# A change to a kernel

A Trainium2 kernel in raw Bass. Each change is traced through the code before it is run; then its result is given, and at the end why.

## The inputs

From the reference program:

~~~python
D_MODEL = 2048
BATCH = 1
SEQ = 256
DEPTH = 1
DILATED_GROUPS = ((128, 1), (512, 4), (2048, 16))
N_ATTN_GROUPS = len(DILATED_GROUPS)
HEADS_PER_GROUP = 4
HEAD_DIM = 128
N_ATTN_HEADS = N_ATTN_GROUPS * HEADS_PER_GROUP
QKV_W = N_ATTN_HEADS * HEAD_DIM
ATTN_OUT = HEADS_PER_GROUP * HEAD_DIM
REL_BUCKETS = 32
REL_MAX_DIST = 2048
D_INNER = 2 * D_MODEL
SSM_HEAD_DIM = 64
SSM_HEADS = D_INNER // SSM_HEAD_DIM
SSM_GROUPS = 8
HEADS_PER_SSM_GROUP = SSM_HEADS // SSM_GROUPS
D_STATE = 128
CONV_K = 4
CHUNK = 128
CONV_DIM = D_INNER + 2 * SSM_GROUPS * D_STATE
D_FF = ((8 * D_MODEL // 3 + 255) // 256) * 256
SPLITS = (QKV_W, QKV_W, QKV_W, D_INNER, CONV_DIM, SSM_HEADS, D_MODEL, D_MODEL)
N_IN = sum(SPLITS)
EPS = 1e-6
BRANCH_WIDTH = D_MODEL // 2
N_BRANCH = 3
PLE_DIM = 256
NORM_EPS = 1e-6
LRU_BLOCK = 64
LRU_BLOCKS = BRANCH_WIDTH // LRU_BLOCK
CONV_WIDTH = 4
LRU_C = 8.0
NSA_HEADS = BRANCH_WIDTH // HEAD_DIM
NSA_KV_HEADS = 2
CMP_BLOCK = 32
CMP_STRIDE = 16
def setup_inputs(seed=0):
    out = dict(first_inputs(seed))
    for name, value in second_inputs(seed + 1).items():
        if name != "x":
            out[name + "_2"] = value
    return out
def setup_inputs(seed=0):
    import zlib
    import numpy as np
    out = dict(_drawn_inputs(seed))
    spreads = {}
    factors = {'b_mod': 3.621,
     'conv_b': 8.0,
     'd_skip': 4.404,
     'ssm_norm_w': 3.161,
     'conv_b_2': 2.744,
     'lru_ba_2': 52.161,
     'lru_bx_2': 22.084,
     'cmp_pos_2': 8.0,
     'nsa_q_gain_2': 8.0,
     'nsa_k_gain_2': 8.0,
     'fox_q_gain_2': 8.0,
     'fox_k_gain_2': 8.0}
    for name, (base, spread) in spreads.items():
        noise = np.random.default_rng([zlib.crc32(name.encode()), seed]).standard_normal(out[name].shape)
        drawn = base * np.exp(spread * noise) if base else spread * noise
        out[name] = jnp.asarray(drawn.astype(out[name].dtype))
    for name, factor in factors.items():
        out[name] = (out[name] * factor).astype(out[name].dtype)
    return out
~~~

## The kernel

This version passes the check below. Parts that the changes do not touch are left out, as marked.

~~~python
from contextlib import ExitStack
import numpy as np
import concourse.bass as bass
from concourse import mybir
F32 = mybir.dt.float32
F32R = mybir.dt.float32r
ALU = mybir.AluOpType
ACT = mybir.ActivationFunctionType
AX = mybir.AxisListType
P = 128
S = 256
D = 2048
DT = D // P
# ... lines 14 to 28 left out
C0, E0 = {}, {}
_c = _e = 0
for _n, _k, _r in PHASES:
    C0[_n], E0[_n] = _c, _e
# ... lines 33 to 49 left out
def one(i):
    return slice(i, i + 1)
# ... lines 52 to 55 left out
def first_and_second_block(nc, w16, w11, wm, cst_d, onehot, xt, pt, wab, cw2, out):
    ctx = ExitStack()
    with ctx:
        BASE = 16512
        CSTB = BASE + 98304
        W = CSTB + 9216
        def sb(name, shape, offset, dt=F32):
            return nc.alloc_sbuf_tensor_at(name, shape, dt, offset=offset)
        def sem(name):
            return ctx.enter_context(nc.semaphore(name))
# ... lines 66 to 69 left out
        act_hi, act_lo = act2[:, :, 0, :], act2[:, :, 1, :]
        cst = sb("cst", [P, NCST], CSTB)
        ones = sb("ones", [P, P], CSTB + 5376)
# ... lines 73 to 76 left out
        gain1 = sb("gain1", [P, DT], CSTB + 7552)
        gain2 = sb("gain2", [P, DT], CSTB + 7616)
# ... lines 79 to 86 left out
        rstd = sb("rstd", [P, S], CSTB + 8192)
        def C(name, a=0, n=1):
            return cst[:, CO[name] + a:CO[name] + a + n]
        def Cd(name, a):
# ... lines 91 to 97 stand in the diff
        mraw_c = sb("mraw_c", [P, 2, 4, 512], W + 73728)
        macc = sb("macc", [P, 512], W + 98304)
        macp = sb("macp", [P, 512], W + 100352)
        mraw_s = sb("mraw_s", [P, 2, 4, 512], W + 32768)
        macs = sb("macs", [P, 512], W + 24576)
# ... lines 103 to 108 stand in the diff
        p_hi, p_lo = p2[:, :, 0, :], p2[:, :, 1, :]
        qkv = sb("qkv", [P, 36, S], W)
# ... lines 111 to 147 left out
        sq1 = sb("sq1", [P, DT, S], W + 16384)
        hid2 = sb("hid2", [P, FF_T, 2, S], W, F32R)
        hid_hi, hid_lo = hid2[:, :, 0, :], hid2[:, :, 1, :]
        tf = sb("tf", [P, 4, S], W + 90112)
# ... lines 152 to 198 left out
        pw = ctx.enter_context(nc.psum_tensor("pw", [P, 6, 512], F32))
        x1_d = nc.dram_tensor("x1_d", [P, DT * S], F32, kind="Internal").ap()
        ac_d = nc.dram_tensor("ac_d", [SG, 8 * S], F32, kind="Internal").ap()
        x1f_d = nc.dram_tensor("x1f_d", [P, DT * S], F32, kind="Internal").ap()
        e_d = nc.dram_tensor("e_d", [P, DT * S], F32, kind="Internal").ap()
        gs_d = nc.dram_tensor("gs_d", [P, DT * S], F32, kind="Internal").ap()
        br_d = nc.dram_tensor("br_d", [4, 3 * 512], F32, kind="Internal").ap()
        bw_d = nc.dram_tensor("bw_d", [4, P, 3 * 512], F32, kind="Internal").ap()
# ... lines 207 to 209 left out
        used = sem("used")
        evac = sem("evac")
        summed = sem("summed")
        shaped = sem("shaped")
        post = sem("post")
# ... lines 215 to 221 stand in the diff
        quarter_hi = sem("quarter_hi")
        quarter_lo = sem("quarter_lo")
# ... lines 224 to 228 left out
        rq, rm, rv, rs = sem("rms_squares"), sem("rms_sum"), sem("rms_recip"), sem("rms_root")
# ... lines 230 to 262 left out
        e_sq, e_ok, e_st, e_in = sem("e_squared"), sem("e_normed"), sem("e_stored"), sem("e_loaded")
        SH0, _p = {}, 0
        for name, n in (("ga", 16), ("fi", 44), ("pg", 16)):
# ... lines 266 to 270 left out
        for name, n in (("lx", 8), ("lg", 8), ("mga", 16), ("bf", 1), ("nq", 20), ("ng", 8), ("mgb", 16),
# ... lines 272 to 279 left out
        RIDES |= {NSA_B + b: [4 * b + n for n in range(4)] for b in range(4)}
        CLOSED = [n for n, b in enumerate(BATCH) if b[0] >= 2]
# ... lines 282 to 294 stand in the diff
                WIDE.append(name in SUMS and not triple)
                FREED.append((by_dve, _n[by_dve]))
# ... lines 297 to 301 left out
        def out_of(n):
            by_dve, count = FREED[n - 1]
            return (summed if by_dve else evac), count
        MORDER = [0, 4, 1, 5, 2, 6, 3, 7] + list(range(8, 24))
        MSTAGES = [(0, 12, mraw_a, 4), (12, 13, mraw_s, 2), (13, 16, mraw_b, 4), (16, 19, mraw_b, 4), (19, 20, mraw_w, 2), (20, 24, mraw_c, 2)]
        MACC = {n: macs if n == 12 else (macc, macp)[n % 2] for n in range(24)}
        MPIECE = {}
        for n0, c0, k, per in ((8, C0["qkv"] + 2, 16, 1.4), (12, C0["ssm0"] + 8, 2, 1), (12.5, C0["ssm0"] + 18, 2, 1), (13, C0["sp0"] + 4, 12, 1), (16, C0["sp1"] + 4, 12, 1),
                               (19, C0["wo"] + 2, 4, 2), (20, C0["fi"] + 4, 16, 4)):
            for i in range(k):
                MPIECE.setdefault(c0 + int(i * per), []).append(int(4 * n0) + i)
        MWAIT = {C0["ssm0"] + 3: (dt_ev, 1), C0["sp0"] + 3: (grp, 5), C0["sp1"] + 3: (grp, 9), C0["fi"] + 3: (used, 2 * C0["fi"])}
        MDVE = {c - 2: ms for c, ms in MPIECE.items()}
# ... lines 315 to 321 stand in the diff
        block = ctx.enter_context(nc.Block())
        @block.sync
        def _(sp):
            sp.dma_start(cst[:, :], cst_d).then_inc(cst_in, 16)
            def piece(m):
# ... lines 327 to 340 stand in the diff
                s = c - C0["qs"]
                if 0 <= s < 12:
                    q, g = s // 3, s % 3
                    sp.dma_start(raw[:, c % 4, :, :].rearrange("p (c k) n -> p c (k n)", c=4),
                                 w16[C0["qs"] + 4 * g:C0["qs"] + 4 * g + 4, :, 4 * q:4 * q + 4, :].rearrange("c p k n -> p c (k n)")).then_inc(raw_in[c % 4], 16)
                elif C0["fo"] <= c < C0["lx"]:
                    n = c - C0["fo"]
                    sp.dma_start(raw[:, c % 4, 0:KFO, :], w11[n:n + 1].rearrange("a p k n -> p (a k) n")).then_inc(raw_in[c % 4], 16)
                else:
                    n = c if c < C0["fo"] else c - NFO
                    sp.dma_start(raw[:, c % 4, :, :], w16[n:n + 1].rearrange("a p k n -> p (a k) n")).then_inc(raw_in[c % 4], 16)
            sp.dma_start(xT[:, :, :], xt).then_inc(x_in, 16)
            sp.dma_start(p_in[:, :, :], pt).then_inc(p_land, 16)
            for c in range(2):
                load(C0["ple"] + c)
# ... lines 356 to 362 stand in the diff
                if c in MWAIT:
                    sp.wait_ge(*MWAIT[c])
                for m in MPIECE.get(c, ()):
                    piece(m)
            for n in range(4):
                sp.wait_ge(out_ok, n + 1)
                if n:
                    sp.wait_ge(out_st, 16 * n)
                sp.dma_start(out[:, n * 4 * S:(n + 1) * 4 * S],
# ... lines 372 to 385 stand in the diff
                if start:
                    pe.wait_ge(*out_of(after or e - 1))
                pe.wait_ge(lo_done, c + 1)
                for k in range(nk):
                    x2 = rhs(k)
                    wh, wl = whi[:, c % 4, k, :], wlo[:, c % 4, k, :]
                    first, last = start and k == 0, stop and k == nk - 1
                    mm = product(acc_of(e), wh, wl, x2, first, last, WIDE[e])
                    if k == 7 or k == nk - 1:
                        mm.then_inc(used, 1)
            def product(acc, wh, wl, x2, first, last, wide):
# ... lines 397 to 405 left out
                    pe.matmul(acc[:, 0:S], wh, x2[:, 1, :], start=False, stop=False)
                    mm = pe.matmul(acc[:, 0:S], wl, x2[:, 0, :], start=False, stop=last)
# ... lines 408 to 418 stand in the diff
                        first, last = q == 0 and k == 0 and i % 2 == 0, q == 3 and k == 3
# ... lines 420 to 427 stand in the diff
                    pe.wait_ge(quarter_lo, 4 * n + q + 1)
                    for i in range(3):
                        if q == 0:
                            pe.wait_ge(lo_done, c + i + 1)
                        for k in range(4 * q, 4 * q + 4):
                            wh, wl = whi[:, (c + i) % 4, k, :], wlo[:, (c + i) % 4, k, :]
                            acc = acc_of(e + i)
                            pe.matmul(acc, wh, act_hi[:, k, :], start=k == 0 and i < 2, stop=False, skip_group_check=True)
                            pe.matmul(acc, wh, act_lo[:, k, :], start=False, stop=False, skip_group_check=True)
                            mm = pe.matmul(acc, wl, act_hi[:, k, :], start=False, stop=k == 15, skip_group_check=True)
                        if q == 3:
                            mm.then_inc(used, 2)
            def mod_block(n, o=pw[:, 5, 0:4]):
                pe.wait_ge(macc_ok, n + 1)
                if n:
                    pe.wait_ge(mod_ok, n)
                if n < NMOD1:
                    pe.wait_ge(macd_ok, n + 1)
                for j in range(4):
                    mm = pe.matmul(o[:, j:j + 1], MACC[n][:, j * P:(j + 1) * P], ones[:, 0:1], start=True, stop=n >= NMOD1)
                    if n < NMOD1:
                        mm = pe.matmul(o[:, j:j + 1], macd[n % 2][:, j * P:(j + 1) * P], ones[:, 0:1], start=False, stop=True)
                mm.then_inc(mod_mm, 1)
# ... lines 451 to 472 stand in the diff
            def halves(c, e, rhs, kts, ms=1):
                pe.wait_ge(lo_done, c + 1)
                for h in range(2):
                    n = 8 // kts // ms
                    for r in range(n):
                        eh = e + (h * n + r)
                        if eh >= 2:
                            pe.wait_ge(*out_of(eh - 1))
                        for m in range(ms):
                            for k in range(kts):
                                kk = 8 * h + (r * ms + m) * kts + k
                                x2 = rhs(k)
                                acc = accp[:, eh % 2, m * S:(m + 1) * S]
# ... lines 486 to 500 stand in the diff
                quarters(3 * q)
                if q == 3:
                    quarters(10)
                    quarters(11)
                    continue
                n = 2 * q + 2
                for j in range(1, 3):
                    mod_rows(n, j)
                quarters(3 * q + 1)
# ... lines 510 to 523 stand in the diff
                if c in MSUM:
                    mod_block(MSUM[c])
            pe.wait_ge(*out_of(E0["qs"] + 12))
# ... lines 527 to 531 left out
            def gs_chunk(c):
                chunk(C0["gs"] + c, E0["gs"] + c, acts)
# ... lines 534 to 598 left out
            def group(i, h, gg):
# ... lines 600 to 639 left out
                for t in range(4):
                    pe.wait_ge(sq_ok, 4 * g + t + 1)
                    pe.matmul(pw[:, 5, 0:S], ones[:, :], sq[:, :], start=t == 0, stop=t == 3).then_inc(ssq_mm, 1)
# ... lines 643 to 655 left out
            for h in range(2):
# ... lines 657 to 660 left out
                eight(f"sp{h}", ys, late(ys, 12, grp, 4 * h + 5))
                pe.wait_ge(mod_ok, 16 + 3 * h)
            for c in range(4):
                pe.wait_ge(lo_done, C0["ap"] + c + 1)
                for h in range(2):
                    e = E0["ap"] + 2 * c + h
                    pe.wait_ge(*out_of(e - 1))
# ... lines 668 to 672 left out
                    mm.then_inc(used, 1)
            eight("ga", acts)
            merged = lambda k: mg2[:, k]
# ... lines 676 to 683 stand in the diff
            def down(i):
                for m in range(2):
                    for q in range(4):
# ... lines 687 to 689 left out
                        chunk(C0["fo"] + 4 * m + q + 8 * i, E0["fo"] + m + 2 * i, rhs,
# ... lines 691 to 695 left out
            rms_summed(4, 2 * S)
            def sixteen(ph, rhs=acts, first=None):
# ... lines 698 to 708 left out
                def rhs(k):
                    if n == 2 and ph == "a" and k == 0:
                        pe.wait_ge(acts_ok, 7)
                    if n == 2 and ph == "b" and k == 0:
                        pe.wait_ge(yb_ok, 8)
                    if n == 2 and ph == "c":
                        pe.wait_ge(yb_ok, 8 + k + 1)
                    return yb2[:, k]
# ... lines 717 to 733 left out
            def head_sum(n, cols=512):
# ... lines 735 to 739 left out
                src = hq_[:, n % 2, :] if cols == 512 else kcs[:, 0, :]
                pe.matmul(pw[:, 5, 0:cols], ones[:, :], src, start=True, stop=True).then_inc(hm, 1)
# ... lines 742 to 760 left out
            for j in range(8):
# ... lines 762 to 764 left out
                if j % 4 == 0:
                    pe.wait_ge(*out_of(e - 1))
                for h in range(2):
# ... lines 768 to 773 left out
                    mm.then_inc(used, 1)
            pe.wait_ge(*out_of(E0["cmp"] + 2))
# ... lines 776 to 808 left out
            def att_turn(b):
# ... lines 810 to 812 left out
                src = (lg3 if kind == 3 else lg2)[:, b % 2]
# ... lines 814 to 855 left out
            for c in range(25):
# ... lines 857 to 860 left out
                if c >= 18 and c % 2 == 0:
                    pe.wait_ge(*out_of(E0["fx"] + c))
# ... lines 863 to 876 left out
        def _(act):
            def hi(c):
                if c >= CHUNKS:
                    return
                act.wait_ge(raw_in[c % 4], c // 4 * 16 + 16)
                if c >= 4:
                    act.wait_ge(used, 2 * (c - 4) + 2)
                k = KFO if C0["fo"] <= c < C0["lx"] else 16
                act.activation(whi[:, c % 4, 0:k, :], raw[:, c % 4, 0:k, :], ACT.Copy).then_inc(hi_done, 1)
            def split_hi(c):
                hi(c + 1)
            def take(c, e, out, func=ACT.Copy, n=S, rows=P, **kw):
                act.wait_ge(used, 2 * (c + SHARED[e]) + 2)
                bank, half = REGION[e]
                act.activation(out, accp[0:rows, bank, half * S:half * S + n], func, **kw).then_inc(evac, 1)
            def root(n, o, v):
                act.wait_ge(rv, n)
                act.activation(o, v, ACT.Sqrt).then_inc(rs, 1)
            def warm_root():
                act.activation(spl[:, 0:1], C("ident"), ACT.Sqrt)
# ... lines 897 to 903 stand in the diff
            def hi_quarter(n, src):
                act.wait_ge(quarter, n + 1)
                t = slice(4 * (n % 4), 4 * (n % 4) + 4)
                act.activation(act_hi[:, t, :], src[:, t, :], ACT.Copy).then_inc(quarter_hi, 1)
            def mod_copy(n):
                act.wait_ge(mod_used, 3 * n + 3)
                if n >= 2:
                    act.wait_ge(mod_mm, n - 1)
                act.activation(MACC[n][:, :], pw[:, 0, :], ACT.Copy).then_inc(macc_ok, 1)
# ... lines 913 to 929 stand in the diff
                    act.activation(sqE[:, :, :], e0T[:, :, :], ACT.Square).then_inc(e_sq, 1)
                hi(c + 2)
                if q < 3:
                    mod_copy(2 * q + 2)
                    if q == 0:
                        root(2, sqT[:, 3, :], sqT[:, 0, :])
# ... lines 936 to 941 stand in the diff
                act.wait_ge(used, 2 * (C0["qs"] + 9 + g) + 2)
                for i in range(4 * g, 4 * g + 4):
                    act.activation(qkv[:, i, :], QACC[i], ACT.Copy).then_inc(evac, 1)
                if g == 0:
                    hi(C0["qkv"] + 1)
            for c in range(C0["qkv"], C0["dt"]):
                split_hi(c + 1)
# ... lines 949 to 951 left out
            split_hi(C0["dt"] + 1)
# ... lines 953 to 961 left out
            def gs_take(c):
# ... lines 963 to 966 left out
                if c % 4 == 3:
                    n = c // 4
                    act.wait_ge(*out_of(E0["gs"] + c + 1))
# ... lines 970 to 982 left out
            def bias(u):
                j, q = UNITS[u]
                nk = P * (q + 1)
                src = bass.AP(tensor=bw_d.tensor, offset=bw_d.offset + j * P * 1536 + 255 - P * q,
                              ap=[[1535, P], [512, 3], [1, nk]])
                act.dma_start(biasT[:, u % 2, :, 0:nk], src).then_inc(bias_in[u % 2], 16)
# ... lines 989 to 1015 left out
            def group(i, h, gg):
# ... lines 1017 to 1019 left out
                act.dma_start(acb[:, :, :, :].rearrange("p r t n -> p (r t n)"),
                              ac_d[one(g), :].to_broadcast([P, 2048])).then_inc(acb_in, 16)
# ... lines 1022 to 1042 left out
                for t in range(4):
# ... lines 1044 to 1046 left out
                    act.activation(sq[:, :], sz[:, t, :], ACT.Square).then_inc(sq_ok, 1)
                act.wait_ge(ssq_v, g + 1)
                act.activation(rstd[:, :], cv[:, 0, :], ACT.Sqrt).then_inc(ssq_r, 1)
            def shape(e, buf, func, **kw):
                act.wait_ge(*out_of(e + 1))
# ... lines 1052 to 1064 left out
            for c in range(4):
                split_hi(C0["ap"] + c + 1)
                for h in range(2):
                    act.wait_ge(used, 2 * (C0["ap"] + c) + h + 1)
# ... lines 1069 to 1071 left out
            act.wait_ge(used, 2 * C0["ga"])
# ... lines 1073 to 1077 left out
            for i in range(4):
# ... lines 1079 to 1081 left out
                for j in range(4 * i, 4 * i + 4):
                    split_hi(C0["ga"] + j + 1)
                    shape(E0["ga"] + j, tm[:, j % 4, :], ACT.Sigmoid)
            act.wait_ge(acts_ok, 2)
# ... lines 1086 to 1100 stand in the diff
            act.wait_ge(used, 2 * C0["fo"])
            act.wait_ge(x1_st, 16)
            act.dma_start(x1r[:, :, :].rearrange("p k n -> p (k n)"), x1_d).then_inc(x1_in, 16)
            for i in range(0, 8):
                for m in range(2):
# ... lines 1106 to 1116 stand in the diff
                hi_quarter(n, accM)
            def biased(ph, n, dst, func):
# ... lines 1119 to 1125 stand in the diff
                split_hi(C0["br" + ph] + n + 1)
                if n % 3 < 2:
                    m = n // 3 * 2 + n % 3
                    if m >= 4:
                        act.wait_ge(*out_of(E0["br" + ph] + (m - 4) // 2 * 4 + 2 + m % 2 + 1))
                    elif m == 0 and ph == "a":
                        act.wait_ge(acts_ok, 7)
                    elif m == 0:
                        act.wait_ge(yb_ok, 8 if ph == "b" else 16)
                    take(C0["br" + ph] + n, E0["br" + ph] + n // 3 * 4 + n % 3, tm2[:, m % 4, :], ACT.Sigmoid,
                         bias=C("b2", B2["mg" + ph] + m))
            def gate_take(ph, t):
                split_hi(C0[ph] + t + 1)
                done = 8 if ph == "fg" else 0
                if t == 0:
                    act.wait_ge(*out_of(E0["brb" if ph == "fg" else "bra"] + 32))
# ... lines 1142 to 1175 left out
            act.wait_ge(*out_of(E0["bf"] + 1))
            act.activation(zf[0:24, :], zf[0:24, :], ACT.Sigmoid).then_inc(zf_ok, 1)
            def head_squares(n, src):
                if n >= 2:
                    act.wait_ge(hm, n - 1)
                act.activation(hq_[:, n % 2, :], src, ACT.Square).then_inc(hq, 1)
# ... lines 1182 to 1187 left out
            for c in range(20):
# ... lines 1189 to 1192 left out
                if c - 2 in NSA_N:
                    if c == 2:
                        act.wait_ge(gn_ok, 1)
                    act.wait_ge(*out_of(E0["nq"] + c))
# ... lines 1197 to 1213 left out
            act.activation(kcs[:, 0, :], pw[:, 0, 0:30], ACT.Square).then_inc(hq, 1)
# ... lines 1215 to 1244 left out
            for c in range(25):
# ... lines 1246 to 1249 left out
                if 2 <= c < 18 and c % 2 == 0:
                    act.wait_ge(*out_of(E0["fx"] + c))
# ... lines 1252 to 1274 left out
        def _(dve):
            def lo(c):
                if c >= CHUNKS:
                    return
                dve.wait_ge(hi_done, c + 1)
                k = KFO if C0["fo"] <= c < C0["lx"] else 16
                dve.tensor_tensor(wlo[:, c % 4, 0:k, :], raw[:, c % 4, 0:k, :],
                                  whi[:, c % 4, 0:k, :].bitcast(F32), ALU.subtract).then_inc(lo_done, 1)
            def split_lo(c):
                lo(c + 1)
            def add(c, e, out):
                dve.wait_ge(used, 2 * c + 2)
                dve.tensor_reduce(out, accp[:, e % 2, :].rearrange("p (a n) -> p n a", a=2), AX.X, ALU.add).then_inc(summed, 1)
            def add_scaled(c, e, out, scale):
                dve.wait_ge(used, 2 * c + 2)
# ... lines 1290 to 1292 left out
            def add_onto(c, e, out):
                dve.wait_ge(used, 2 * c + 2)
# ... lines 1295 to 1318 left out
                dve.drain()
            def mod_piece(m):
# ... lines 1321 to 1327 stand in the diff
                        ins = dve.tensor_scalar(acc[:, :], src[:, 0, :], cact[:, 0:1], None, ALU.mult)
                    else:
                        ins = dve.scalar_tensor_tensor(acc[:, :], src[:, k, :], cact[:, a:a + 1], acc[:, :], ALU.mult, ALU.add)
                    if k < 3:
                        dve.drain()
                ins.then_inc(mod_used, 1)
                if j < 3:
                    dve.drain()
                else:
# ... lines 1337 to 1343 stand in the diff
                for k in range(1, 4):
                    dve.drain()
                    ins = dve.scalar_tensor_tensor(acc[:, :], src[:, k, :], cact[:, k:k + 1], acc[:, :], ALU.mult, ALU.add)
                ins.then_inc(mod_used_d, 1)
# ... lines 1348 to 1379 left out
            dve.memset(ones[:, :], 1.0).then_inc(ones_ok, 1)
# ... lines 1381 to 1388 left out
            def modulate(m, src, gain, norm, sh, sc):
                t = slice(4 * m, 4 * m + 4)
# ... lines 1391 to 1393 left out
                for k in range(4 * m, 4 * m + 4):
                    ins = dve.tensor_scalar(src[:, k, :], src[:, k, :], gain[:, k:k + 1], modT[:, sh + k:sh + k + 1],
                                            ALU.mult, ALU.add)
                ins.then_inc(quarter, 1)
            def low_quarter(n, src):
                dve.wait_ge(quarter_hi, n + 1)
                t = slice(4 * (n % 4), 4 * (n % 4) + 4)
# ... lines 1401 to 1409 stand in the diff
                                  rstd[:, :].rearrange("p (a n) -> p a n", a=1).to_broadcast([P, 4, S]), ALU.mult)
            mod_first(1)
# ... lines 1412 to 1426 stand in the diff
                    dve.drain().then_inc(rq, 1)
                lo(c + 2)
# ... lines 1429 to 1431 left out
                if q == 0:
                    rms_root(2, pw[:, 4, 0:S], sqT[:, 1, :], D, sqT[:, 3, :], sems=((rm, 2), rv, (rs, 2), sqT[:, 2, :], sqT[:, 0, :]))
                if q == 1:
                    for k in range(16):
                        dve.scalar_tensor_tensor(e0T[:, k, :], e0T[:, k, :], C("pleg", k), sqT[:, 3, :], ALU.mult, ALU.mult)
                    dve.drain().then_inc(e_ok, 1)
            lo(C0["qkv"])
            lo(C0["qkv"] + 1)
            for c in range(C0["qkv"], C0["dt"]):
                split_lo(c + 1)
# ... lines 1442 to 1445 left out
            dve.wait_ge(used, 2 * C0["dt"] + 2)
# ... lines 1447 to 1450 left out
            dve.wait_ge(*out_of(E0["gs"]))
# ... lines 1452 to 1462 left out
            dve.tensor_scalar(dts[:, 2, 0:P], dts[:, 1, 0:P], dts[:, 1, P - 1:P], -1.0, ALU.subtract, ALU.mult).then_inc(ac_ok, 1)
# ... lines 1464 to 1511 left out
            def group(i, h, gg):
# ... lines 1513 to 1516 left out
                def convolve(j):
                    dve.wait_ge(*out_of((E0[ph] + 10 * gg + j + 20 * i) + 1))
# ... lines 1519 to 1570 left out
                dve.wait_ge(*out_of((E0[ph] + 10 * gg + 9 + 20 * i) + 1))
# ... lines 1572 to 1586 left out
                dve.tensor_tensor(y_lo[:, k, :], sz[:, :, :], y_hi[:, k, :].bitcast(F32), ALU.subtract).then_inc(grp, 1)
# ... lines 1588 to 1630 left out
            dve.wait_ge(x_in, 32)
            dve.memset(ssum[:, :, :], 0.0)
            dve.drain()
            for j in range(16):
                c, e = C0["wo"] + j, E0["wo"] + j
                split_lo(c + 1)
                ride(c)
                ins = add_scaled(c, e, x1[:, j, :], modT[:, 32 + j:33 + j])
                dve.drain()
# ... lines 1640 to 1652 stand in the diff
                dve.wait_ge(shaped, SH0["fi"] + f + 1)
                o = hf[:, f % 2, :]
                dve.drain()
                dve.tensor_tensor(o, tf[:, 2 * f % 4, :], tf[:, 2 * f % 4 + 1, :], ALU.mult)
                dve.drain()
                dve.tensor_copy(hid_hi[:, f, :], o)
                dve.drain()
# ... lines 1660 to 1668 stand in the diff
                        ins.then_inc(hid_ok, 1)
            dve.drain().then_inc(acts_ok, 1)
# ... lines 1671 to 1674 left out
            for i in range(0, 8):
                for m in range(2):
                    for q in range(4):
                        c = C0["fo"] + 4 * m + q + 8 * i
                        split_lo(c + 1)
                    k = one(i * 2 + m)
                    add_scaled(c, E0["fo"] + m + 2 * i, x1r[:, i * 2 + m, :], modT[:, 80 + i * 2 + m:81 + i * 2 + m])
# ... lines 1682 to 1685 left out
                    dve.tensor_tensor(ssum[:, 0:1, :], ssum[:, 0:1, :], sqt, ALU.add)
                    dve.tensor_scalar(sqt, sqt, fin, None, ALU.mult)
# ... lines 1688 to 1693 stand in the diff
            dve.tensor_scalar(w, pw[:, 4, S:2 * S], 1.0 / D, None, ALU.mult)
            dve.drain()
# ... lines 1696 to 1701 left out
            newton(rstd[:, :], w, tmp)
            def normed(m):
                for k in range(4 * m, 4 * m + 4):
                    ins = dve.scalar_tensor_tensor(accM[:, k, :], x1r[:, k, :], lcon[:, k // 8, k % 8:k % 8 + 1], rstd[:, :], ALU.mult, ALU.mult)
                ins.then_inc(quarter, 1)
            normed(0)
            for m in range(1, 4):
# ... lines 1709 to 1714 stand in the diff
                dve.drain().then_inc(acts_ok, 1)
            for n in range(2):
                ins = dve.memset(ub2[:, n, 0:3], 0.0)
            dve.drain().then_inc(pad_ok, 1)
            def conv2(t):
                u, o = ub2[:, t % 2:t % 2 + 1, :], uc[:, one(t), :]
                dve.tensor_scalar(o, u[:, :, 0:S], Cd("cw2", t * 4), Cd("cb2", t), ALU.mult, ALU.add)
                for k in range(1, 4):
                    dve.drain()
# ... lines 1724 to 1730 stand in the diff
            for i in range(2):
                split_lo(C0["lg"] + 4 * i + 1)
# ... lines 1733 to 1736 left out
                split_lo(C0["lg"] + 4 * i + 2)
# ... lines 1738 to 1744 left out
                split_lo(C0["lg"] + 4 * i + 3)
# ... lines 1746 to 1753 left out
                for t in range(4):
                    dve.wait_ge(*out_of(E0["lg"] + 4 * i + t + 1))
# ... lines 1756 to 1760 left out
            def branch_post(ph, n):
                split_lo(C0["br" + ph] + n + 1)
                if n % 3 == 2:
                    for h in range(2):
# ... lines 1765 to 1767 left out
                        dve.wait_ge(*out_of(e - 1))
                        dve.wait_ge(used, 2 * (C0["br" + ph] + n) + h + 1)
# ... lines 1770 to 1780 left out
            dve.wait_ge(*out_of(E0["bf"] + 1))
# ... lines 1782 to 1803 left out
            def block_tokens():
                for x in range(2):
                    for v in range(2):
                        src = nk[:, 8 + 2 * x + v, :].rearrange("p (c t) -> p t c", t=16)
# ... lines 1808 to 1814 left out
            for c in range(2, 20):
# ... lines 1816 to 1819 left out
                if c == 12:
                    dve.wait_ge(*out_of(E0["nq"] + 12))
# ... lines 1822 to 1825 left out
                if c == 14:
                    dve.tensor_tensor(kall(kp_lo), kall(kp), kall(kp_hi).bitcast(F32), ALU.subtract).then_inc(kp_ok, 1)
# ... lines 1828 to 1881 left out
            def gated(ph, src, t):
                dve.wait_ge(*out_of(E0[ph] + t + 1))
# ... lines 1884 to 1886 left out
                pair(yb_hi[:, t, :], yb_lo[:, t, :], src[:, t, :]).then_inc(yb_ok, 1)
# ... lines 1888 to 1971 left out
def pack(a):
# ... lines 1973 to 1978 left out
    sp = f("w_ssm_proj")[0]
# ... lines 1980 to 2009 left out
    chunks += [tiles(w2[:, o2["lx"]]), tiles(w2[:, o2["lg"]]),
               tiles(gates(w2)), tiles(w2[:, o2["q"]]), tiles(w2[:, o2["kv"]]), hidden, merged(0),
               tiles(w2[:, o2["ng"]]), tiles(w2[:, o2["fx"]]), merged(1),
               tiles(w2[:, o2["fg"]]), merged(2),
               tiles(f("w_out_2")[0]),
               tiles(f("w_ple_gate_2")[0])]
    w16 = np.concatenate([c.reshape(-1, P, 16, P) for c in chunks])
    w11 = np.ascontiguousarray(tiles(f("w_ffn_out")[0], KFO).reshape(NFO, P, KFO, P))
    wm = np.ascontiguousarray(f("w_mod")[0].reshape(4, 4, P, 24, 512).transpose(3, 0, 2, 1, 4))
# ... lines 2019 to 2044 left out
    for name, src in (("gnq", "nsa_q_gain_2"), ("gnk", "nsa_k_gain_2"), ("gfq", "fox_q_gain_2"), ("gfk", "fox_k_gain_2")):
# ... lines 2046 to 2077 left out
~~~

## The check

Each version is built for the chip and then run in the instruction-level simulator with its race detector on. The run must end, and the outputs must be finite and agree with the reference within bounds. A version can fail by a data race, a semaphore race, a deadlock, NaN or inf, wrong values, a read of memory that it has not written, or a refusal by the build. The simulator fills memory that was never written with NaN and refuses most reads of bytes that still belong to an earlier tile.

## Change 1, to the kernel above

~~~diff
--- before.py
+++ after.py
@@ -91,7 +91,7 @@
             return cst[:, CO[name] + a:CO[name] + a + 1]
         ident = C("ident", 0, 128)
         xT = sb("xT", [P, DT, S], W)
-        sqT = sb("sqT", [P, DT, S], W + 16384)
+        sqT = sb("sqT", [P, 4, S], W + 16384)
         mraw_a = sb("mraw_a", [P, 4, 4, 512], W + 36864)
         mraw_b = sb("mraw_b", [P, 4, 4, 512], W + 57344)
         mraw_w = sb("mraw_w", [P, 2, 4, 512], W)
@@ -103,6 +103,8 @@
         cz = sb("cz", [P, 16, 64], W + 69632)
         macd = [sb(f"macd{n}", [P, 512], W + o) for n, o in enumerate((96256, 102400))]
         e0T = sb("e0T", [P, DT, S], W + 73728)
+        mraw_x = sb("mraw_x", [P, 2, 4, 512], W + 20480)
+        sqX = sb("sqX", [P, DT, S], BASE + 65536)
         sqE = sb("sqE", [P, DT, S], BASE + 81920)
         p_in = sb("p_in", [P, 2, S], W + 90112)
         p2 = sb("p2", [P, 2, 2, S], W + 92160, F32R)
@@ -215,7 +217,8 @@
         cst_in = sem("cst_in")
         x_in = sem("x_in")
         ones_ok = sem("ones_ok")
-        mod_in = [sem(f"mod_in{j}") for j in range(4)]
+        mod_in = [sem(f"mod_in{j}") for j in range(6)]
+        mod_late = [sem(f"mod_late{j}") for j in range(4)]
         mod_used = sem("mod_used")
         mod_used_d, macd_ok = sem("mod_used_by_dve"), sem("macd_ok")
         quarter = sem("quarter")
@@ -282,13 +285,13 @@
         UNITS = [(j, q) for j in range(4) for q in (1, 0)]
         GS = [[3 + 2 * u, 4 + 2 * u] if u < 5 else [8 + u] for u in range(8)]
         SUMS = ("qkv", "dt", "sp0", "sp1", "ga", "wo", "fi", "fo", "w2", "pg")
-        TRIPLES = ("lx",)
+        TRIPLES = ("lx", "fi")
         FREED, WIDE, REGION, SHARED, _n = [], [], [], [], {True: 0, False: 0}
         for name, _, r in PHASES:
             for i in range(r):
-                by_dve = name in SUMS or name[:2] == "br" and i % 4 >= 2
+                triple = name in TRIPLES and i < 3
+                by_dve = name in SUMS and not triple or name[:2] == "br" and i % 4 >= 2
                 _n[by_dve] += 1
-                triple = name in TRIPLES and i < 3
                 e = len(FREED)
                 REGION.append(((e + 1) % 2 if triple and i == 0 else E0[name] % 2 if triple else e % 2, 1 if triple and i == 2 else 0))
                 SHARED.append(1 if triple and i == 1 else 0)
@@ -315,7 +318,11 @@
         MLAST = {m // 4: c for c, ms in MDVE.items() for m in ms if m % 4 == 3 and m // 4 != 12}
         MSUM = {c + 1: n for n, c in MLAST.items()}
         MDONE = {c + 2: n for n, c in MLAST.items()}
+        def mod_landed(m):
+            return (mod_in[m % 6], m // 6 * 16 + 16) if m < 32 else (mod_late[m % 4], (m - 32) // 4 * 16 + 16)
         def mod_slot(m):
+            if m < 32:
+                return mraw_a[:, m % 6] if m % 6 < 4 else mraw_x[:, m % 6 - 4]
             for a, b, buf, ring in MSTAGES:
                 if 4 * a <= m < 4 * b:
                     return buf[:, (m - 4 * a) % ring]
@@ -327,14 +334,14 @@
                 for a, b, _, ring in MSTAGES:
                     if 32 <= m and 4 * a <= m < 4 * b:
                         sp.wait_ge(mod_used_d, 8)
-                        sp.wait_ge(mod_used, max(4 * a, m - ring + 1) - 8)
-                if m < 32 and m >= 4:
-                    if m % 4 == 0:
-                        sp.wait_ge(mod_used_d, m // 4)
+                        sp.wait_ge(mod_used, max(32, 4 * a, m - ring + 1) - 8)
+                if 6 <= m < 32:
+                    if (m - 6) % 4 == 0:
+                        sp.wait_ge(mod_used_d, (m - 6) // 4 + 1)
                     else:
-                        sp.wait_ge(mod_used, 3 * (m // 4 - 1) + m % 4)
+                        sp.wait_ge(mod_used, 3 * ((m - 6) // 4) + (m - 6) % 4)
                 b = MORDER[m // 4]
-                sp.dma_start(mod_slot(m), wm[one(b), m % 4].rearrange("a p k n -> p (a k) n")).then_inc(mod_in[m % 4], 16)
+                sp.dma_start(mod_slot(m), wm[one(b), m % 4].rearrange("a p k n -> p (a k) n")).then_inc(mod_landed(m)[0], 16)
             def load(c):
                 if c >= 4:
                     sp.wait_ge(used, 2 * (c - 4) + 2)
@@ -356,7 +363,9 @@
             for q in range(4):
                 for m in range(8 * q, 8 * q + 8):
                     piece(m)
-                for g in range(3):
+                    if m % 8 == 5:
+                        load(C0["qs"] + 3 * q)
+                for g in range(1, 3):
                     load(C0["qs"] + 3 * q + g)
             for c in range(C0["qkv"], CHUNKS):
                 load(c)
@@ -372,14 +381,6 @@
                              x2T[:, 4 * n:4 * n + 4, :].rearrange("p k n -> p (k n)")).then_inc(out_st, 16)
             sp.wait_ge(out_st, 64)
         NRUN = CHUNKS
-        @block.gpsimd
-        def _(pool):
-            def lo_quarter(n, src):
-                pool.wait_ge(quarter_hi, n + 1)
-                t = slice(4 * (n % 4), 4 * (n % 4) + 4)
-                nc.gpsimd.tensor_tensor(act_lo[:, t, :], src[:, t, :], act_hi[:, t, :].bitcast(F32), ALU.subtract).then_inc(quarter_lo, 1)
-            for m in range(4, 8):
-                lo_quarter(m, sq1)
         @block.tensor
         def _(pe):
             def chunk(c, e, rhs, nk=16, start=True, stop=True, after=None):
@@ -408,11 +409,11 @@
                 return mm
             def acts(k):
                 return act2[:, k]
-            def quarters(s, parts=range(4)):
+            def quarters(s):
                 q, g, c = s // 3, s % 3, C0["qs"] + s
                 pe.wait_ge(lo_done, c + 1)
                 pe.wait_ge(quarter_lo, q + 1)
-                for i in parts:
+                for i in range(4):
                     acc = QACC[4 * g + i]
                     for k in range(4):
                         wh, wl = whi[:, c % 4, 4 * i + k, :], wlo[:, c % 4, 4 * i + k, :]
@@ -420,8 +421,7 @@
                         pe.matmul(acc, wh, act_hi[:, 4 * q + k, :], start=first, stop=False, skip_group_check=True)
                         pe.matmul(acc, wh, act_lo[:, 4 * q + k, :], start=False, stop=False, skip_group_check=True)
                         mm = pe.matmul(acc, wl, act_hi[:, 4 * q + k, :], start=False, stop=last, skip_group_check=True)
-                if 3 in parts:
-                    mm.then_inc(used, 2)
+                mm.then_inc(used, 2)
             def triple(c, e, n):
                 pe.wait_ge(*out_of(e))
                 for q in range(4):
@@ -451,22 +451,11 @@
             def mod_rows(n, j):
                 if j == 1 and n:
                     pe.wait_ge(macc_ok, n)
-                pe.wait_ge(mod_in[j], 16 * n + 16)
+                pe.wait_ge(*mod_landed(4 * n + j))
                 for k in range(4):
                     mm = pe.matmul(pw[64 * (k % 2):64 * (k % 2) + 64, 0, :], cz[:, 4 * j + k, :], mod_slot(4 * n + j)[:, k, :],
                                    start=j == 1 and k < 2, stop=j == 3 and k >= 2)
                 mm.then_inc(mod_used, 1)
-            def first_chunk(c, e, n):
-                def rhs(k):
-                    if k % 4 == 0:
-                        pe.wait_ge(quarter_lo, 4 * n + k // 4 + 1)
-                    return acts(k)
-                chunk(c, e, rhs)
-            def rms(n, src):
-                pe.wait_ge(rq, n)
-                for k in range(DT):
-                    mm = pe.matmul(pw[:, 4, 0:S], ones[:, :], src[:, k, :], start=k == 0, stop=k == DT - 1)
-                mm.then_inc(rm, 1)
             def rms_summed(n, cols, src=ssum[:, :, :].rearrange("p a n -> p (a n)")):
                 pe.wait_ge(rq, n)
                 pe.matmul(pw[:, 4, 0:cols], ones[:, :], src[:, 0:cols], start=True, stop=True).then_inc(rm, 1)
@@ -486,15 +475,18 @@
                                 mm = product(acc, whi[:, c % 4, kk, :], wlo[:, c % 4, kk, :], x2, k == 0, k == kts - 1, False)
                     mm.then_inc(used, 1)
             pe.wait_ge(ones_ok, 1)
-            rms(1, sqT)
             pe.wait_ge(cz_ok, 1)
             pe.wait_ge(p_ok, 1)
-            for n in range(2):
-                halves(C0["ple"] + n, E0["ple"] + 4 * n, lambda k: p2[:, k], 2, ms=2)
-                for j in range(1, 4):
-                    mod_rows(n, j)
+            halves(C0["ple"], E0["ple"], lambda k: p2[:, k], 2, ms=2)
+            for j in range(1, 4):
+                mod_rows(0, j)
+            rms_summed(1, S, sqX[:, 0, :])
+            for j in range(1, 3):
+                mod_rows(1, j)
             mod_block(0)
+            mod_rows(1, 3)
             mod_block(1)
+            halves(C0["ple"] + 1, E0["ple"] + 4, lambda k: p2[:, k], 2, ms=2)
             for q in range(4):
                 if q == 0:
                     pe.wait_ge(*out_of(8))
@@ -510,14 +502,14 @@
                 if q == 0:
                     rms_summed(2, S, sqE[:, 0, :])
                 mod_rows(n, 3)
-                for j in range(1, 4):
+                for j in range(1, 3):
                     mod_rows(n + 1, j)
                 mod_block(n)
+                mod_rows(n + 1, 3)
+                mod_block(n + 1)
                 if q == 0:
                     pe.wait_ge(rv, 2)
-                quarters(3 * q + 2, range(1))
-                mod_block(n + 1)
-                quarters(3 * q + 2, range(1, 4))
+                quarters(3 * q + 2)
             for c in range(C0["qkv"], C0["gs"]):
                 e = E0["qkv"] + c - C0["qkv"]
                 chunk(c, e, acts, after={E0["qkv"]: E0["qs"] + 2, E0["qkv"] + 1: E0["qs"] + 4}.get(e))
@@ -676,8 +668,8 @@
             pe.wait_ge(mg_ok, 1)
             eight("wo", merged, late(merged, 15, acts_ok, 2))
             rms_summed(3, S)
-            first_chunk(C0["fi"], E0["fi"], 1)
-            for c in range(C0["fi"] + 1, C0["fo"]):
+            triple(C0["fi"], E0["fi"], 1)
+            for c in range(C0["fi"] + 3, C0["fo"]):
                 chunk(c, E0["fi"] + c - C0["fi"], acts)
                 if c in MSUM:
                     mod_block(MSUM[c])
@@ -897,7 +889,7 @@
             act.wait_ge(cst_in, 16)
             act.activation(cact[:, :], C("c", 0, 16), ACT.Silu).then_inc(cact_ok, 1)
             act.wait_ge(x_in, 16)
-            act.activation(sqT[:, :, :], xT[:, :, :], ACT.Square).then_inc(rq, 1)
+            act.activation(sqX[:, 8:16, :], xT[:, 8:16, :], ACT.Square).then_inc(e_sq, 1)
             for n in range(2):
                 act.activation(nudge[:, n:n + 1], C("c", n, 1), ACT.Copy).then_inc(silu_d, 1)
             act.activation(nudge[:, 2:3], C("c"), ACT.Copy).then_inc(s0_ev, 1)
@@ -913,17 +905,21 @@
             hi(0)
             hi(1)
             root(1, rstd[:, :], sqT[:, 0, :])
-            for c in range(2):
+            def embed_take(c):
                 for h in range(2):
                     act.wait_ge(used, 2 * (C0["ple"] + c) + h + 1)
                     for r in range(2):
                         m = 8 * c + 4 * h + 2 * r
                         act.activation(e0T[:, m:m + 2, :], accp[:, r, :].rearrange("p (m n) -> p m n", m=2), ACT.Copy).then_inc(evac, 1)
-                mod_copy(c)
+            embed_take(0)
+            mod_copy(0)
+            hi(C0["qs"])
+            mod_copy(1)
             for q in range(4):
                 c = C0["qs"] + 3 * q
-                hi(c)
                 hi_quarter(q, xT)
+                if q == 0:
+                    embed_take(1)
                 hi(c + 1)
                 if q == 0:
                     act.wait_ge(*out_of(8))
@@ -936,6 +932,7 @@
                     if q == 1:
                         act.wait_ge(e_ok, 1)
                         act.dma_start(e_d, e0T[:, :, :].rearrange("p k n -> p (k n)")).then_inc(e_st, 16)
+                    hi(c + 3)
                     mod_copy(2 * q + 3)
             hi(C0["qkv"])
             for g in range(3):
@@ -1086,15 +1083,22 @@
             act.dma_start(x1[:, :, :], xt).then_inc(x_in, 16)
             for j in range(16):
                 split_hi(C0["wo"] + j + 1)
+            hi(C0["fi"] + 2)
             warm_root()
             act.wait_ge(x1_ok, 1)
             act.dma_start(x1_d, x1[:, :, :].rearrange("p k n -> p (k n)")).then_inc(x1_st, 16)
             root(3, rstd[:, :], xq[:, 0, :])
+            hi(C0["fi"] + 3)
             for n in range(4, 8):
                 hi_quarter(n, sq1)
             act.wait_ge(acts_ok, 3)
             for j in range(2 * FF_T):
-                split_hi(C0["fi"] + j + 1)
+                if j == 1:
+                    hi(C0["fi"] + 4)
+                if j >= 3:
+                    split_hi(C0["fi"] + j + 1)
+                if j < 3:
+                    take(C0["fi"] + j, E0["fi"] + j, tf[:, j, :])
                 if j % 2 == 0:
                     shape(E0["fi"] + j, tf[:, j % 4, :], ACT.Silu)
             act.wait_ge(acts_ok, 4)
@@ -1106,11 +1110,13 @@
                     for q in range(4):
                         c = C0["fo"] + 4 * m + q + 8 * i
                         split_hi(c + 1)
+            hi(C0["lx"] + 2)
             act.wait_ge(rq, 4)
             act.dma_start(x1f_d, x1r[:, :, :].rearrange("p k n -> p (k n)")).then_inc(x1f_st, 16)
             warm_root()
             root(4, rstd[:, :], stat[:, 2, :])
             root(5, root3[:, :], stat[:, 3, :])
+            hi(C0["lx"] + 3)
             for n in range(8, 12):
                 if n == 10:
                     act.wait_ge(x1f_st, 16)
@@ -1119,7 +1125,10 @@
                 for i in range(0, n):
                     for j in range(4):
                         c, e = C0[ph] + j + 4 * i, E0[ph] + j + 4 * i
-                        split_hi(c + 1)
+                        if (i, j) == (0, 1):
+                            split_hi(c + 2)
+                        if j + 4 * i >= 3:
+                            split_hi(c + 1)
                         act.wait_ge(post, max(1, j + 4 * i))
                         take(c, e, dst(i, j), func, bias=Cd("b2", i * 4 + (B2[ph] + j)))
             def branch_take(ph, n):
@@ -1321,7 +1330,7 @@
                 n, j = m // 4, m % 4
                 acc = MACC[n]
                 src = mod_slot(m)
-                dve.wait_ge(mod_in[j], 16 * n + 16)
+                dve.wait_ge(*mod_landed(m))
                 for k in range(4):
                     a = 4 * j + k
                     if a == 0:
@@ -1337,7 +1346,7 @@
                     dve.drain().then_inc(macc_ok, 1)
             def mod_first(n):
                 acc, src = macd[n % 2], mod_slot(4 * n)
-                dve.wait_ge(mod_in[0], 16 * n + 16)
+                dve.wait_ge(*mod_landed(4 * n))
                 if n >= 2:
                     dve.wait_ge(mod_mm, n - 1)
                 dve.tensor_scalar(acc[:, :], src[:, 0, :], cact[:, 0:1], None, ALU.mult)
@@ -1401,9 +1410,16 @@
                 dve.tensor_tensor(act_lo[:, t, :], src[:, t, :], act_hi[:, t, :].bitcast(F32), ALU.subtract).then_inc(quarter_lo, 1)
             dve.wait_ge(p_land, 16)
             pair(p_hi[:, :, :], p_lo[:, :, :], p_in[:, :, :]).then_inc(p_ok, 1)
+            dve.wait_ge(x_in, 16)
+            dve.tensor_tensor(sqX[:, 0:8, :], xT[:, 0:8, :], xT[:, 0:8, :], ALU.mult)
             lo(0)
             lo(1)
             mod_first(0)
+            dve.wait_ge(e_sq, 1)
+            for k in (8, 4, 2, 1):
+                dve.drain()
+                dve.tensor_tensor(sqX[:, 0:k, :], sqX[:, 0:k, :], sqX[:, k:2 * k, :], ALU.add)
+            dve.drain().then_inc(rq, 1)
             rms_root(1, pw[:, 4, 0:S], sqT[:, 1, :], D, sems=((rm, 1), rv, (rs, 1), sqT[:, 2, :], sqT[:, 0, :]))
             for m in range(4):
                 dve.tensor_tensor(xT[:, 4 * m:4 * m + 4, :], xT[:, 4 * m:4 * m + 4, :],
@@ -1412,15 +1428,15 @@
             for q in range(4):
                 c = C0["qs"] + 3 * q
                 mod_finish(2 * q)
+                lo(c)
                 mod_finish(2 * q + 1)
                 modulate(q, xT, gain1, C("n1", 0, 16), 0, 16)
-                lo(c)
                 low_quarter(q, xT)
                 if q == 3:
                     dve.drain().then_inc(acts_ok, 1)
                 lo(c + 1)
                 if q == 0:
-                    dve.wait_ge(e_sq, 1)
+                    dve.wait_ge(e_sq, 2)
                     for k in (8, 4, 2, 1):
                         dve.tensor_tensor(sqE[:, 0:k, :], sqE[:, 0:k, :], sqE[:, k:2 * k, :], ALU.add)
                         dve.drain()
@@ -1640,13 +1656,18 @@
                 dve.tensor_tensor(sq1[:, 14, :], x1[:, j, :], x1[:, j, :], ALU.mult)
                 dve.drain()
                 dve.tensor_tensor(ssum[:, 0, :], ssum[:, 0, :], sq1[:, 14, :], ALU.add)
+            dve.drain().then_inc(rq, 1)
             dve.drain().then_inc(x1_ok, 1)
-            dve.drain().then_inc(rq, 1)
+            lo(C0["fi"] + 2)
             rms_root(3, pw[:, 4, 0:S], xq[:, 1, :], D, sems=((rm, 3), rv, (rs, 3), xq[:, 2, :], xq[:, 0, :]))
             wide_rstd = rstd[:, :].rearrange("p (a n) -> p a n", a=1).to_broadcast([P, 4, S])
             for m in range(4):
                 dve.tensor_tensor(sq1[:, 4 * m:4 * m + 4, :], x1[:, 4 * m:4 * m + 4, :], wide_rstd, ALU.mult)
                 modulate(m, sq1, gain2, C("n2", 0, 16), 48, 64)
+                if m:
+                    low_quarter(3 + m, sq1)
+            low_quarter(7, sq1)
+            lo(C0["fi"] + 3)
             dve.wait_ge(x1_st, 16)
             dve.drain().then_inc(acts_ok, 1)
             def hidden(f):
@@ -1660,9 +1681,15 @@
                 return dve.tensor_tensor(hid_lo[:, f, :], o, hid_hi[:, f, :].bitcast(F32), ALU.subtract)
             for j in range(2 * FF_T):
                 c, e = C0["fi"] + j, E0["fi"] + j
-                split_lo(c + 1)
+                if j == 1:
+                    lo(c + 3)
+                if j >= 3:
+                    split_lo(c + 1)
                 ride(c)
-                add(c, e, tf[:, j % 4, :])
+                if j >= 3:
+                    add(c, e, tf[:, j % 4, :])
+                elif j:
+                    dve.wait_ge(*out_of(e + 1))
                 if j % 2:
                     ins = hidden(j // 2)
                     if j == 2 * FF_T - 3:
@@ -1688,6 +1715,7 @@
                     dve.drain()
                     dve.scalar_tensor_tensor(ssum[:, 1:2, :], sqt, fin, ssum[:, 1:2, :], ALU.mult, ALU.add)
             dve.drain().then_inc(rq, 1)
+            lo(C0["lx"] + 2)
             v3, w, rec, rec3, tmp = (stat[:, k, :] for k in range(5))
             dve.wait_ge(rm, 4)
             dve.tensor_scalar(v3, pw[:, 4, 0:S], 1.0 / D, EPS, ALU.mult, ALU.add)
@@ -1709,6 +1737,7 @@
                 normed(m)
                 low_quarter(7 + m, accM)
             low_quarter(11, accM)
+            lo(C0["lx"] + 3)
             dve.wait_ge(rs, 5)
             newton(root3[:, :], v3, tmp)
             for _ in range(2):
@@ -1724,7 +1753,10 @@
                     ins = dve.scalar_tensor_tensor(o, u[:, :, k:k + S], Cd("cw2", t * 4 + k), o, ALU.mult, ALU.add)
                 ins.then_inc(post, 1)
             for j in range(8):
-                split_lo(C0["lx"] + j + 1)
+                if j == 1:
+                    lo(C0["lx"] + 4)
+                if j >= 3:
+                    split_lo(C0["lx"] + j + 1)
                 dve.wait_ge(*out_of(E0["lx"] + j + 1))
                 conv2(j)
             dve.drain().then_inc(uc_ok, 1)
~~~

### Trace

1. Hunks in order.
   - `sqT` shrinks to 4 rows. `mraw_x` arrives at W+20480 and `sqX` at BASE+65536.
   - `mod_in` grows to 6 semaphores, and `mod_late` adds 4.
   - "fi" joins `TRIPLES`, which alters `FREED`, `REGION`, `SHARED` and `WIDE`.
   - `mod_landed` and `mod_slot` use a ring of 6 for m < 32, and the waits in `piece` follow.
   - The sync queue loads the first qs chunk of each q after piece 8q+5.
   - The gpsimd block, which made `quarter_lo` 5 to 8, goes.
   - `quarters` loses `parts`; `first_chunk` and `rms` go.
   - The PE start is reordered: half of ple, mod rows, then `rms_summed(1, ...)`.
   - The mod blocks inside the q loop move, and fi starts with `triple`.
   - ACT squares half of x into `sqX`, and its embed, hi and copy calls move. fi and lx get earlier `hi` calls.
   - DVE squares and folds the other half of `sqX`, `e_sq` is now waited at 2, and `lo` and `low_quarter` calls move.

2. Space. `sqT` takes 4·256·4 = 4096 bytes, W+16384 to W+20480. `mraw_x` takes 2·4·512·4 = 16384 bytes, to W+36864, where `mraw_a` starts. The sqT rows named in printed code are 0 to 3. The two buffers abut and do not overlap.

3. Piece ring. m=6 waits `mod_used_d` ≥ 1, the consumer of m=0. m=7 waits `mod_used` ≥ 1, the consumer of m=1. m=31 gives m-6=25, so `mod_used` ≥ 18+1 = 19, and piece 25 (n=6, j=1) is increment 3·6+1 = 19. Arrival: m=31 uses `mod_in[1]` at 5·16+16 = 96, its sixth DMA (1, 7, 13, 19, 25, 31). Each slot has one DMA in flight per semaphore. The ring closes.

4. Late pieces. m=32 uses `mod_late[0]` at 16. Its `mod_used` wait is max(32, 32, 29)-8 = 24, with `mod_used_d` ≥ 8, which covers every early piece. Good.

5. `mraw_x` against `qkv` (W to W+36864). The last `mraw_x` pieces are 28 and 29. DVE reads 28 itself, and PE reads 29 in `mod_rows(7, 1)` at q=2. The qkv chunks that fill the upper tiles come later in PE order, and their evacuation waits `used`. The overlap is ordered.

6. `sqX` ordering. ACT writes rows 8:16 and raises `e_sq` to 1. DVE waits x_in 16, writes rows 0:8, waits `e_sq` 1, and drains before each fold and before `rq`. The second Square raises `e_sq` to 2, matching the new wait. The lines placing raw, whi, wlo and act2 are left out. `sqE` at BASE+81920 already sits in that region, and nothing printed shows a clash.

7. PE start. Its order is `ones_ok`, `cz_ok`, `p_ok`, `halves(C0["ple"], E0["ple"], ..., 2, ms=2)`, `mod_rows(0, 1..3)`, then `rms_summed(1, S, sqX[:, 0, :])`, whose matmul raises `rm`. Before the change `rms(1, sqT)` came before any `halves`. Question: can the first `halves` finish without anything that depends on `rm`?

8. Run `halves` for c=0, e=0. That E0["ple"] is 0 agrees with the PE's `out_of(8)` after two calls of four regions. n = 8//2//2 = 2.
   - h=0: eh = 0, 1, with no `out_of` wait, and `used` becomes 1.
   - h=1, r=0: eh = 2, so `if eh >= 2: pe.wait_ge(*out_of(eh - 1))` is `out_of(1)`, that is FREED[0]. "ple" is neither in `SUMS` nor a "br" name, so the pair is (evac, 1).

   The PE therefore stands at evac ≥ 1 inside the first `halves`, with `used` at 1 and `rm` at 0.

9. Who raises `evac` to 1? In ACT program order: the Silu, the Square, the nudges, then `hi(0)`, `hi(1)`, `root(1, rstd[:, :], sqT[:, 0, :])`, and only then `embed_take(0)`, whose `then_inc(evac, 1)` is the first one. The lines between the nudges and `hi(0)` are the printed definitions of `hi_quarter` and `mod_copy`, plus diff context. `def embed_take` is only a definition; its call follows the root.

10. `root(1, ...)` does `act.wait_ge(rv, 1)`. `rv` is raised in DVE's `rms_root(1, pw[:, 4, 0:S], ..., sems=((rm, 1), rv, (rs, 1), ...))`. Its body is left out, but the call passes (rm, 1) as its entry wait and reads pw bank 4, which at this point only the PE's sum fills. So `rv` needs rm ≥ 1.

11. Suspicion: a cycle. PE waits evac 1 before it reaches `rms_summed(1)`. ACT waits rv 1 before `embed_take(0)`. DVE waits rm 1 before raising `rv`. Could DVE supply `evac`? No: FREED[0] names `evac`, and every printed `evac` increment is on ACT. Could `rm` come from another place? `rms_summed` raises it only in PE order, and no printed call precedes this one. ACT cannot pass its own root, since the Trainium skill (TensorE: Matmul & The Clock Gate) describes ScalarE's queue as strict FIFO, and the same page has PE matmuls in program order, with only LDWEIGHTS pulled ahead. The old order had `rms` first, so `rm` rose before any evacuation was needed. The cycle stands.

12. fi start. `triple` handles three chunks. Its regions go to ACT through `take`, and DVE waits `out_of(e + 1)` for j=1, 2. `low_quarter` for 4 to 7 replaces the removed gpsimd block: m=1, 2, 3 give 4, 5, 6, then 7. ACT's `hi_quarter(4)` waits quarter 5, raised by `modulate(0)`, so each low quarter has its partner. `rq` now precedes `x1_ok`; both come from drained points.

13. Hi and lo for fi. `hi(C0["fi"]+2)` follows wo's `split_hi`, which reaches fi+0 on its last trip; fi+1 comes at j=0, `hi(fi+4)` at j=1, after fi+3. The order reads fi, fi+2, fi+3, fi+1 if wo's last trip stops at fi+0, since `split_hi(c)` calls `hi(c + 1)`. With the argument C0["wo"]+j+1, j=15 gives `hi(fi + 1)`. So the order is fi+1, fi+2, fi+3, fi+4, and DVE's `lo` calls match.

14. Weighing. The rings, the fold and the fi order hold on the printed lines. The cycle at the start depends on no timing: PE at evac 1, ACT at rv 1, DVE at rm 1. It is met before any output is written and before any later hunk runs. The forecast is a hang near the start.

Verdict before the run: it deadlocks (chance of passing: 4 in 100).

### Result

The version deadlocked.

~~~text
DeadlockException: Deadlock detected!
simulate(): machine quiescent with 53 timeline(s) still parked — deadlock:
  core 0 I-1561: parked on SemWait { wait: SyncWait { sync_type: semaphore, id: 107, ant_name: Some("evac"), wait_mode: sem_ge_imm, wait_value: Some(1), wait_reg: None }, receive_overhead_ns: 29 }
  core 0 I-1579: parked on DeviceAcqui
~~~

## Trying a fix

Steps 8 to 11 found this cycle. The message's `evac` with wait_value 1 is the PE's wait inside the first `halves`; the second entry is cut. A repair must let ACT empty the first ple region before it waits for `rv`. Moving `root(1, ...)` behind `embed_take(0)` does so and keeps the new PE order.

~~~diff
--- before.py
+++ after.py
@@ -905,5 +905,4 @@
             hi(0)
             hi(1)
-            root(1, rstd[:, :], sqT[:, 0, :])
             def embed_take(c):
                 for h in range(2):
@@ -913,4 +912,5 @@
                         act.activation(e0T[:, m:m + 2, :], accp[:, r, :].rearrange("p (m n) -> p m n", m=2), ACT.Copy).then_inc(evac, 1)
             embed_take(0)
+            root(1, rstd[:, :], sqT[:, 0, :])
             mod_copy(0)
             hi(C0["qs"])
~~~

After `hi(1)`, ACT meets `used` 1 and raises `evac` to 2; the PE finishes `halves`, raises `rm`, and DVE's `rv` releases the root. What `mod_copy(0)` waits for still precedes the PE's `macc_ok` wait in PE order. The second `embed_take` needs `quarter` 1, which follows `mod_block(1)`, before the second `halves`, so no like cycle shows. Counts and space stay unchanged. The chief risk is a fault hidden later, in the left-out callers of `biased` or in fi's shared tiles. Chance of passing: 80 in 100.

The patched version passed the check.

The run confirms that the start no longer hangs and that no later fault shows in the simulator; the patched version was not run on a chip. It cures the fault and keeps the change's PE order. That `quarter` 1 "follows `mod_block(1)`" rests on the left-out body of `mod_finish`. The "must" before the run is too strict: `rms_summed(1, ...)` issued ahead of the first `halves`, where `rms(1, sqT)` stood, would break this cycle as well, but that was not run. The other hunks were not tested alone.

## Why change 1 failed

An evacuation that the PE needs before it reaches a sum must not stand, in ACT's program order, behind a wait on that sum's result. The rule comes from the code's own waits, with in-order engine queues from the skill page. `rms(1, sqT)` ahead of both `halves` calls protected the old order. Nothing timed enters the cycle, so a chip would hang too.

The trace in hindsight. Steps 8 to 11 hold and decide the case. Step 13 is false at "reaches fi+0 on its last trip" and at "fi+1 comes at j=0": the last wo trip calls `split_hi(C0["fi"])`, which is `hi` of fi+1, as the same step then states. Step 4 is false in one term: m=32 falls in the stage `(0, 12, mraw_a, 4)`, so `4 * a` is 0 and the expression is max(32, 0, 29)-8, which is still 24. Steps 6 and 10 lean on left-out lines: the buffer placement and the `rms_root` body. The patched version keeps the ring, the fold and the fi hunks unchanged; its pass shows them free of a reported fault together, in the simulator only.

To carry over. When a matmul that feeds a statistic is moved behind other PE work, check whether that work waits for an evacuation which its engine issues only after waiting for the statistic.
